# Trunk: S5 scan, window pooling, GLU, short convolution, output projection

A Trainium2 kernel in Tile, and a series of changes to it. Each change is traced through the code, then its result is given.

The kernel keeps activations transposed, with features on partitions and T = 1024 positions along the free dimension, and splits the fp32 operands of its projections into high and low `F32R` parts so that a product is three matmuls. Three projections use seven block products in place of eight: `Pair` objects do this for the GLU and the short convolution, and the final loop over `t` in `range(NS)` does it for the output projection in the order `JT`. That loop takes block columns of `y2d` into `big` and into `td0` and `td1`, weight blocks of `scout` into `raw` and the `t` slots, and adds the PSUM banks into output tiles in the `HB` slots. Work is placed by hand in lists keyed by step: step t runs `j_post(t - 1)`, then `j_pre[t]`, then `j_mm(t)`. Waits follow from the order in which the code reads and writes the tiles, DRAM tiles such as `y2d` included.

## The inputs

The reference program's inputs, by name, type and shape:

~~~text
x: float32 [1, 1024, 1024]
norm_g: float32 [2, 1024]
final_g: float32 [1024]
ev_w_in: float32 [1, 1024, 4096]
ev_w_out: float32 [1, 2048, 1024]
s5_a_re: float32 [1, 64, 64]
s5_a_im: float32 [1, 64, 64]
s5_log_dt: float32 [1, 64]
s5_b_re: float32 [1, 64, 64, 16]
s5_b_im: float32 [1, 64, 64, 16]
s5_c_re: float32 [1, 64, 16, 64]
s5_c_im: float32 [1, 64, 16, 64]
s5_d: float32 [1, 1024]
s5_w_glu: float32 [1, 1024, 2048]
s5_b_glu: float32 [1, 2048]
pool_w: float32 [1, 4, 256, 256]
pool_scale: float32 [1, 1024]
sc_w_in: float32 [1, 1024, 8192]
sc_conv_w: float32 [1, 3, 2048]
sc_conv_b: float32 [1, 2048]
sc_w_out: float32 [1, 2048, 1024]
~~~

## The kernel

This version passes the check below. Parts that the changes do not touch are left out, as marked.

~~~python
import math
from contextlib import ExitStack
import concourse.bass as bass
import concourse.tile as tile
from concourse import mybir
from concourse._compat import with_exitstack
F32 = mybir.dt.float32
F32R = mybir.dt.float32r
I32 = mybir.dt.int32
AF = mybir.ActivationFunctionType
ALU = mybir.AluOpType
P = 128
T = 1024
D = 1024
NK = D // P
NG = 64
NH = 16
NJ = 8
NC = 128
EPS = 1e-6
MAGIC = 12582912.0
@with_exitstack
def trunk(ctx: ExitStack, tc: tile.TileContext, a: dict, out: bass.AP):
    nc = tc.nc
    ctx.enter_context(tc.manual_schedule())
    cp = ctx.enter_context(tc.tile_pool(name="cp", bufs=1))
    ap_ = ctx.enter_context(tc.tile_pool(name="actp", bufs=1))
    wp = ctx.enter_context(tc.tile_pool(name="wp", bufs=2))
    sp = ctx.enter_context(tc.tile_pool(name="sp", bufs=1))
    dp = ctx.enter_context(tc.tile_pool(name="dp", bufs=1, space=bass.MemoryType.DRAM))
    ps_acc = ctx.enter_context(tc.tile_pool(name="ps_acc", bufs=3, space=bass.MemoryType.PSUM))
    ps_aux = ctx.enter_context(tc.tile_pool(name="ps_aux", bufs=2, space=bass.MemoryType.PSUM))
    V, A, G, PE, S = nc.vector, nc.scalar, nc.gpsimd, nc.tensor, nc.sync
    LD = nc.scalar
    ctr = [0]
    def slot(tag, shape, dtype=F32):
        ctr[0] += 1
        return sp.tile(shape, dtype, tag=tag, name=f"{tag}_{ctr[0]}")
    def blk(t):
        return t.rearrange("p (j c) -> p j c", j=NJ)
    vec = cp.tile([P, 112], F32, name="vec")
# ... lines 42 to 45 left out
    def acc_tile():
        ctr[0] += 1
        return ps_acc.tile([P, T], F32, tag="acc", name=f"acc_{ctr[0]}")
    def aux_tile():
        ctr[0] += 1
        return ps_aux.tile([P, 512], F32, tag="aux", name=f"aux_{ctr[0]}")
    act = {}
    def act_slot(k, shape):
        ctr[0] += 1
        return ap_.tile(shape, F32R, tag=f"a{k}", name=f"a{k}_{ctr[0]}")
    def act_tiles(k, shape=(T,)):
        t = act_slot(k, [P, 2, *shape])
        act[k] = (t[:, 0], t[:, 1])
        return act[k]
    def split_to(h, l, src, scale=None, e=None):
        if scale is None:
            A.activation(h, src, AF.Copy)
            (e or V).tensor_tensor(out=l, in0=src, in1=h, op=ALU.subtract)
        else:
            A.activation(h, src, AF.Copy, scale=scale)
            V.scalar_tensor_tensor(out=l, in0=src, scalar=scale, in1=h, op0=ALU.mult, op1=ALU.subtract)
    units = []
    class Unit:
        def __init__(self, src, mm, evac=None, cols=T, fetch=None):
            self.src, self.mm, self.evac, self.cols, self.fetch = src, mm, evac, cols, fetch
    def load(u):
        ctr[0] += 1
        u.raw = wp.tile([P, T], F32, tag="raw", name=f"raw_{ctr[0]}")
        LD.dma_start(u.raw[:, : u.cols], u.src)
    def wsplit(u):
        ctr[0] += 1
        u.hi = wp.tile([P, T], F32R, tag="whi", name=f"whi_{ctr[0]}")
        u.lo = wp.tile([P, T], F32R, tag="wlo", name=f"wlo_{ctr[0]}")
        c = u.cols
        split_to(u.hi[:, :c], u.lo[:, :c], u.raw[:, :c])
# ... lines 81 to 89 left out
    def spread(work, n):
        done = 0
        for i in range(n):
            upto = (i + 1) * len(work) // n
            yield work[done:upto]
            done = upto
    def mm_full(u, work):
        u.acc = acc_tile()
        places = spread(work, NK - 1)
        for k in range(NK):
            if k:
                for f in next(places):
                    f()
            mm_k(u, u.acc, k, k == 0, k == NK - 1, act[k])
    pre, mids, post = {}, {}, {}
    def at(d, s, f):
        d.setdefault(s, []).append(f)
# ... lines 107 to 125 left out
        def rows():
            dg = dst()
            for i in range(0, n, 512):
                w = min(512, n - i)
                ps = aux_tile()
                PE.matmul(ps[:, :w], lhsT=ones, rhs=dg[:, i : i + w], start=True, stop=True)
                A.activation(dg[:, i : i + w], ps[:, :w], AF.Copy)
        return [small, rows]
    rs = {}
    ud = [dp.tile([P, NJ, NC], F32, name=f"ud{k}") for k in range(NK)]
    yd = [dp.tile([P, NJ, NC], F32, name=f"yd{k}") for k in range(NK)]
    sgad = [dp.tile([P, T], F32, name=f"sgad{k}") for k in range(NK)]
    ybd = [dp.tile([P, T], F32, name=f"ybd{k}") for k in range(NK)]
    hpd = [dp.tile([P, T], F32, name=f"hpd{k}") for k in range(NK)]
    y2d = dp.tile([16, P, T], F32, name="y2d")
    hrd = [dp.tile([P, T], F32, name=f"hrd{k}") for k in range(NK)]
    kd = dp.tile([NG, NH, 15, NH], F32, name="kd")
    md = dp.tile([P, NG, P], F32, name="md")
    con = cp.tile([P, 80], F32, name="con")
    ident = cp.tile([P, P], F32, name="ident")
    ones = cp.tile([P, P], F32, name="ones")
# ... lines 147 to 149 left out
    sgn = cp.tile([P, 1], F32, name="sgn")
    half_pi = cp.tile([P, 1], F32, name="half_pi")
# ... lines 152 to 154 left out
    rsm = cp.tile([P, 3, 8], F32, name="rsm")
    skip = cp.tile([P, NG], F32, name="skip")
    psch = cp.tile([P, 8], F32, name="psch")
    bgh = cp.tile([P, 8], F32, name="bgh")
    LR = slot("LR", [P, 2, NG, 8])
    lreW = cp.tile([P, 32], F32, name="lreW")
    limW = cp.tile([P, 2, 32], F32, name="limW")
    lre2 = cp.tile([P, 32], F32, name="lre2")
    lim2 = cp.tile([P, 2, 32], F32, name="lim2")
    fri = cp.tile([P, 2, NG], F32, name="fri")
    s5 = {}
    def s5_loads_small():
        s5["tmp"] = slot("td0", [P, 32, NG])
        S.dma_start(s5["tmp"][:, 0:4], a["s5s"])
# ... lines 169 to 177 left out
    def tt(e, o, x, y, op):
        e.tensor_tensor(out=o, in0=x, in1=y, op=op)
    def ts(e, o, x, s1, op0, s2=None, op1=None):
        if s2 is None:
            e.tensor_scalar(out=o, in0=x, scalar1=s1, scalar2=None, op0=op0)
        else:
            e.tensor_scalar(out=o, in0=x, scalar1=s1, scalar2=s2, op0=op0, op1=op1)
    LN2HI = 0.693359375
    LN2LO = -2.12194440e-4
    EXPC = [1.0 / math.factorial(n) for n in range(2, 8)]
# ... lines 188 to 209 left out
    TWO_PI = 2.0 * math.pi
# ... lines 211 to 213 left out
    def cmul(e, ore, oim, ar, ai, br, bi, t):
        tt(e, t, ai, bi, ALU.mult)
        tt(e, ore, ar, br, ALU.mult)
        tt(e, ore, ore, t, ALU.subtract)
        tt(e, t, ai, br, ALU.mult)
        tt(e, oim, ar, bi, ALU.mult)
        tt(e, oim, oim, t, ALU.add)
    def s5_tables():
# ... lines 222 to 245 left out
        L = lambda ri, r0, r1: LR[:, ri, :, r0:r1]
# ... lines 247 to 279 left out
    def s5_skip():
        t = slot("t9", [P, NG, NH])
        tt(V, t, mask.unsqueeze(1).to_broadcast([P, NG, NH]), skip.unsqueeze(2).to_broadcast([P, NG, NH]), ALU.mult)
        tt(V, s5["K"], s5["K"], t, ALU.add)
# ... lines 284 to 298 left out
    IW = P + NH
    def z_ic():
        s5["IC"] = [slot(f"td{i}", [P, 8, IW]) for i in range(2)]
        for t in s5["IC"]:
            A.activation(t[:, :, 0:P], ident.unsqueeze(1).to_broadcast([P, 8, P]), AF.Copy)
    def z_build(k):
        gs = slice(8 * k, 8 * k + 8)
        Z = slot(f"t{2 + k % 2}", [P, 8, NH, NJ])
# ... lines 307 to 327 left out
    def u_load(k, tag):
        t = slot(tag, [P, 8, NC])
        LD.dma_start(t, ud[k].rearrange("(g h) j c -> (h j) g c", g=8))
        s5["U"][k] = t
    def x_work(k):
        def piece(q):
            W, U = s5["W"], s5["U"][k]
# ... lines 335 to 344 left out
    def s5_kd():
        z = slot("t9", [P, 8, 112])
        V.memset(z, 0.0)
        S.dma_start(kd.rearrange("g h s x -> (g h) (s x)")[:, 128:240].rearrange("(p e) x -> p e x", e=8), z)
        for j in range(NJ):
            S.dma_start(kd[:, :, j, :].rearrange("g h x -> h g x"), s5["K"][j::NJ])
        for j in range(NJ):
            S.dma_start(md[j::NJ].rearrange("h g m -> h g m"), kd[:, :, j : j + 8, :].rearrange("g h s x -> h g (s x)"))
# ... lines 353 to 359 left out
        def product(x, f, first):
            if first:
                tmp["t"] = slot("t9", [P, 2, 8, NC // 2])[:, :, :, 0:n]
            tt(V, tmp["t"], x, f, ALU.mult)
        take = lambda: tt(V, dst, dst, tmp["t"], ALU.add)
        return [lambda: product(src, re, True), take, lambda: product(src[:, ::-1], im, False), take]
    def s5_scan():
        W = s5["W"]
# ... lines 368 to 391 left out
    def mi_load(pk):
        Mi = slot(f"td{pk % 2}", [P, 16, P])
        S.dma_start(Mi, md[:, 16 * pk : 16 * pk + 16])
        s5["Mi", pk] = Mi
# ... lines 396 to 413 left out
    def y_store(k):
        dst = yd[k].rearrange("(g h) j c -> h j g c", g=8)
        for i in range(NJ):
            S.dma_start(dst[:, NJ - 1 - i], s5["Y", k][NH * i : NH * i + NH])
    def evac_ua(m):
        def f(u):
            t = slot("t0", [P, T])
            tt(V, t, u.acc, rs["t"], ALU.mult)
            S.dma_start(ud[m].rearrange("p j c -> p (j c)"), t)
        return f
    def silu2(g, acc, th=None):
        th = acc if th is None else th
        tt(V, g, acc, rs["t"], ALU.mult)
        A.activation(th, g, AF.Tanh, scale=0.5)
        V.scalar_tensor_tensor(out=g, in0=th, scalar=1.0, in1=g, op0=ALU.add, op1=ALU.mult)
    def evac_ga(m):
        def f(u):
            g = slot(f"t{m % 2}", [P, T])
            silu2(g, u.acc)
            if m == 6:
                rs["sga"] = g
            else:
                S.dma_start(sgad[m], g)
        return f
    def shift_add(o, x, s):
        tt(V, o[:, s * P :], x[:, s * P :], x[:, : T - s * P], ALU.add) if s < 8 else None
        ob, xb = blk(o), blk(x)
        tt(V, ob[:, 0:s, 1:], xb[:, 0:s, 1:], xb[:, 8 - s : 8, 0 : P - 1], ALU.add)
        V.tensor_copy(ob[:, 0:s, 0:1], xb[:, 0:s, 0:1])
    pl = {}
    def evac_ub(m):
        gi, kk = m // 2, m % 2
        def f(u):
            w = 2 << gi
            x = slot(f"t{kk}", [P, T])
            tt(V, x, u.acc, rs["t"], ALU.mult)
            cur = x
            for lv in range(gi + 1):
                o = slot(f"t{2 + lv % 2}", [P, T])
                shift_add(o, cur, 1 << lv)
                cur = o
            p = slot("t4", [P, T])
            V.scalar_tensor_tensor(out=p, in0=cur, scalar=1.0 / w, in1=x, op0=ALU.mult, op1=ALU.subtract)
            iv = invc[:, 16 * gi : 16 * gi + 16].rearrange("p (j c) -> p j c", c=2)
            pb, xb, cbk = blk(p), blk(x), blk(cur)
            tt(V, pb[:, :, 0:2], cbk[:, :, 0:2], iv, ALU.mult)
            tt(V, pb[:, :, 0:2], pb[:, :, 0:2], xb[:, :, 0:2], ALU.subtract)
            if kk == 0:
                pl["h"] = slot("td0", [P, 2, T], F32R)
                pl["l"] = slot("td1", [P, 2, T], F32R)
            split_to(pl["h"][:, kk], pl["l"][:, kk], p)
        return f
    def evac_gb(m):
        def f(u):
            g = slot(f"t{5 + m % 2}", [P, T])
            silu2(g, u.acc, slot("t7", [P, T]))
            pl["g", m % 2] = g
        return f
    def mm_pool(u, work):
        u.accs = []
        for d in range(2):
            acc = acc_tile()
            for k in range(2):
                mm_k(u, acc, k, k == 0, k == 1, (pl["h"][:, k], pl["l"][:, k]), wk=2 * d + k)
            u.accs.append(acc)
    def evac_pool(gi):
        def f(u):
            for d in range(2):
                m = 2 * gi + d
                y = slot("t8" if d == 0 else "t4", [P, T])
                V.scalar_tensor_tensor(out=y, in0=u.accs[d], scalar=psch[:, m : m + 1], in1=pl["g", d],
                                       op0=ALU.mult, op1=ALU.mult)
                S.dma_start(ybd[m], y)
        return f
    D_ = {}
    def fetch(name, m, tags, src):
        def f():
            t = D_[name, m] = slot(tags[m % len(tags)], [P, T])
            LD.dma_start(t, src(m))
        return f
    def evac_fb(m):
        def f(u):
            x = D_["x", m]
            tt(V, x, u.acc, x, ALU.add)
            S.dma_start(hpd[m], x)
        return f
    HB = ("LR", "C1", "B1", "B2", "C2", "t8", "K", "t7")
    H0, H1 = slice(0, 512), slice(512, T)
    PARTS = {1: ("A11", "B11"), 6: ("S2", "T2"), 7: ("S3", "T3"), 5: ("S1", "T1"),
             2: ("A12", "B21"), 4: ("A22", "T4"), 3: ("S4", "B22")}
    ORDER = (1, 6, 7, 5, 2, 4, 3)
    op_ = {}
    def op_tiles(name):
        if name in ("B11", "T2"):
            if name == "B11":
                op_["big"] = slot("big", [P, 4, 4, 512], F32R)
            i = 0 if name == "B11" else 2
            op_[name] = (op_["big"][:, i], op_["big"][:, i + 1])
        elif name == "B21":
            op_[name] = tuple(slot(f"td{i}", [P, 4, 512], F32R) for i in range(2))
        else:
            i = 2 * ("T3", "T1", "T4", "B22").index(name)
            op_[name] = (act_slot(i, [P, 4, 512]), act_slot(i + 1, [P, 4, 512]))
    def op_split(name, k, src, scale=None, e=None):
        if k == 0:
            op_tiles(name)
        h, l = op_[name]
        split_to(h[:, k], l[:, k], src, scale, e)
    wring, bring = [0], [0, [None] * 3, None]
    class Pair:
        def __init__(self, i, src, name, out, late, fetch=None):
            self.i, self.src, self.name, self.out, self.late, self.fetch = i, src, name, out, late, fetch
            self.bank, self.w, self.done = {}, {}, set()
        def load(self):
            self.raw = []
            for j in range(2):
                ctr[0] += 1
                t = slot(f"t{j}", [P, T]) if self.i % 2 else wp.tile([P, T], F32, tag="raw", name=f"raw_{ctr[0]}")
                LD.dma_start(t, self.src[j])
                self.raw.append(t)
            r0, r1 = self.raw
            self.a = {"A11": r0[:, H0], "A12": r0[:, H1], "A21": r1[:, H0], "A22": r1[:, H1]}
        def sums(self, i):
# ... lines 537 to 539 left out
            if i == 6:
                st = slot(f"t{2 + self.i % 2}", [P, 2, 512])
                a["S1"], a["S2"] = st[:, 0], st[:, 1]
                tt(G, a["S1"], a["A21"], a["A22"], ALU.add)
                tt(G, a["S2"], a["S1"], a["A11"], ALU.subtract)
            elif i == 7:
                a["S3"] = a["A11"]
                tt(G, a["S3"], a["A11"], a["A21"], ALU.subtract)
            else:
                a["S4"] = a["S2"]
                tt(G, a["S4"], a["A12"], a["S2"], ALU.subtract)
        def split(self, i):
            ctr[0] += 1
            t = wp.tile([P, 2, 512], F32R, tag=("whi", "wlo")[wring[0] % 2], name=f"ws_{ctr[0]}")
            wring[0] += 1
            self.w[i] = t
            split_to(t[:, 0], t[:, 1], self.a[PARTS[i][0]])
        def mm(self, i):
            r = bring[0] % 6
# ... lines 559 to 562 left out
            bring[0] += 1
            h, l = op_[PARTS[i][1]]
            w = self.w[i]
            for k in range(4):
                w1, w2 = w[:, 0, k * P : k * P + P], w[:, 1, k * P : k * P + P]
                for j, (wt, x) in enumerate(((w1, h), (w1, l), (w2, h))):
                    PE.matmul(bank, lhsT=wt, rhs=x[:, k], start=k == 0 and j == 0, stop=k == 3 and j == 2)
        def post(self, i):
            bk = self.bank[i]
            if i == 1:
                self.o = [self.out(0), None]
                A.activation(self.o[0][:, H0], bk, AF.Copy)
            elif i == 6:
                tt(V, self.o[0][:, H1], self.o[0][:, H0], bk, ALU.add)
                if 2 in self.done:
                    self.first()
            elif i == 2:
                if 6 in self.done:
                    self.first()
            elif i == 7:
                self.o[1] = self.out(1)
                tt(V, self.o[1][:, H0], self.o[0][:, H1], bk, ALU.add)
            elif i == 5:
                tt(V, self.o[1][:, H1], self.o[1][:, H0], bk, ALU.add)
                tt(V, self.o[0][:, H1], self.o[0][:, H1], bk, ALU.add)
            elif i == 4:
                tt(V, self.o[1][:, H0], self.o[1][:, H0], bk, ALU.add)
                if self.fetch:
# ... lines 591 to 593 left out
            self.done.add(i)
            return self.late(self.o) if i == 3 else []
        def first(self):
            tt(V, self.o[0][:, H0], self.o[0][:, H0], self.bank[2], ALU.add)
    START = {"glu": (1, 6, 2, 7, 5, 4, 3), "sc": (1, 2, 6, 7, 5, 4, 3)}
    BANKS = {"glu": ((0, 0), (1, 0), (2, 0), (0, 1), (1, 1), (2, 1)), "sc": ((0, 0), (1, 0), (2, 0), (2, 1), (0, 1), (1, 1))}
    def sequence(pairs, kind):
        st = [(pairs[j], i) for i in START[kind][:5] for j in range(2)]
        st += [(pairs[j], i) for j, i in ((0, 4), (0, 3), (1, 4), (1, 3))]
        return st + [(p, i) for p in pairs[2:] for i in ORDER]
    def run_pairs(pairs, kind, work, pework, tail):
# ... lines 605 to 609 left out
        loads = {seq.index((p, 3)) - 1: pairs[p.i + 2] for p in pairs[:-2]}
        for t, (p, i) in enumerate(seq):
            for f in work.get(t, []):
                f()
# ... lines 614 to 633 left out
    def begin_pairs(pairs, kind):
        seq = sequence(pairs, kind)
        for p, i in seq[:2]:
            p.split(i)
        for p, i in seq[:4]:
            p.sums(i)
    def glu_pair(m):
        def out(j):
            t = slot(HB[m] if j else ("t9", "t6")[m % 2], [P, T])
            if j:
                D_["ya", m] = t
            return t
        def fetch():
            D_["sga", m] = slot(f"t{4 + m % 2}", [P, T])
            LD.dma_start(D_["sga", m], sgad[m])
        def late(o):
            s, y = D_["sga", m], o[1]
            return [
# ... lines 652 to 659 left out
        def f(u):
            x = D_["hp", m]
            h = D_["h", m] = slot(HB[m], [P, T])
            tt(V, h, u.acc, x, ALU.add)
            S.dma_start(hrd[m], h)
            if m == 0:
                ss2["a"] = slot("t6", [P, T])
                A.activation(ss2["a"], h, AF.Square)
            else:
                q = slot(f"t{4 + m % 2}", [P, T])
                A.activation(q, h, AF.Square)
                tt(G, ss2["a"], ss2["a"], q, ALU.add)
        return f
    def fa_half(m, hs):
# ... lines 674 to 681 left out
        if hs is H1:
            S.dma_start(hrd[m], h)
    def ss_half(m, hs):
        tt(V, ss2["a"][:, hs], ss2["a"][:, hs], ss2["q"][:, m % 2], ALU.add)
    def mm_halves(hs):
        def f(u, work):
            places = spread(work, 15)
            us = [units[idx["fa", m]] for m in (6, 7)]
            for i, u in enumerate(us):
                if hs is H0:
                    u.acc = acc_tile()
                for k in range(NK):
                    if i or k:
                        for g in next(places):
                            g()
                    h, l = act[k]
                    w1, w2 = u.hi[:, k * P : k * P + P], u.lo[:, k * P : k * P + P]
                    for j, (w, x) in enumerate(((w1, h), (w1, l), (w2, h))):
                        PE.matmul(u.acc[:, hs], lhsT=w, rhs=x[:, hs], start=k == 0 and j == 0, stop=k == NK - 1 and j == 2)
        return f
    H_ = {}
    def x_pair(i):
        def late(v):
            H_["t"] = [None, None]
            c = H_["c"]
            def start(j):
                t = H_["t"][j] = slot(HB[2 + j], [P, T])
                n = 2 * i + j
                A.activation(t, v[j], AF.Identity, bias=cb[:, n : n + 1], scale=cw[2][:, n : n + 1])
            def tap(j, s):
                n = 2 * i + j
# ... lines 713 to 718 left out
            return [lambda: tt(G, v[1], v[1], c[1], ALU.mult), lambda: tt(V, v[0], v[0], c[0], ALU.mult),
                    lambda: start(0), lambda: tap(0, 1), lambda: tap(0, 2),
                    lambda: start(1), lambda: tap(1, 1), lambda: tap(1, 2)]
        return late
    def g_pair(i):
        def late(g):
            def one(j):
                th = slot(f"t{4 + j}", [P, T])
                A.activation(th, g[j], AF.Tanh, scale=0.5)
                V.scalar_tensor_tensor(out=g[j], in0=th, scalar=1.0, in1=g[j], op0=ALU.add, op1=ALU.mult)
                tt(G, H_["t"][j], H_["t"][j], g[j], ALU.mult)
            return [lambda: one(0), lambda: None, lambda: one(1)]
        return late
    def b_pair(i):
        def late(b):
            def one(j):
                tt(V, b[j], b[j], H_["t"][j], ALU.mult)
                S.dma_start(y2d[2 * i + j], b[j])
            return [lambda: one(0), lambda: one(1)]
        return late
    SC = (("c", 32, lambda i: lambda o: [], ("t9", HB[0])), ("x", 0, x_pair, ("t6", HB[1])),
          ("g", 48, g_pair, (HB[4], HB[5])), ("b", 16, b_pair, (HB[6], HB[7])))
    def sc_pair(i, j):
        key, base, kind, tags = SC[j]
        def out(r):
            if r == 0:
                H_[key] = [None, None]
            t = H_[key][r] = slot(tags[r], [P, T])
            return t
        return Pair(4 * i + j, (scin[base + 2 * i], scin[base + 2 * i + 1]), (key, i), out, kind(i))
    J_ = {"T": {}, "o": {}, "w": {}, "raw": {}, "h": {}, "bank": {}, "ring": 0, "acc": [None] * 3}
    JT = (1, 5, 7, 6, 4, 2, 3)
    JO = {0: (HB[0], HB[1]), 1: (HB[4], HB[5]), 2: (HB[2], HB[3]), 3: (HB[6], HB[7])}
    def y2_load(o, n0, n, hs):
        S.dma_start(o, y2d[n0 : n0 + n, :, hs].rearrange("n p t -> p n t"))
    def x_load(k, hs):
        if "x" not in J_:
            J_["x"] = slot("big", [P, 8, T])
        y2_load(J_["x"][:, 2 * k : 2 * k + 2, hs], 2 * k, 2, hs)
    def b21_load(k):
        y2_load(J_["x"][:, 2 * k : 2 * k + 2, H1], 8 + 2 * k, 2, H0)
    def y22_load(k):
        if k % 2 == 0:
            J_["y22", k // 2] = slot(f"td{k // 2}", [P, 4, 512])
        y2_load(J_["y22", k // 2][:, 2 * (k % 2) : 2 * (k % 2) + 2], 8 + 2 * k, 2, H1)
    def x0(n):
        return J_["x"][:, n, H0]
    def x1(n):
        return J_["x"][:, n, H1]
    def b22(n):
        return J_["y22", n // 4][:, n % 4]
    def jb_sum(i, n, e):
        if i == 5:
            tt(e, x0(n), x1(n), x0(n), ALU.subtract)
        elif i == 7:
            tt(e, x1(n), x1(n), b22(n), ALU.subtract)
        elif i == 6:
            tt(e, x0(n), b22(n), x0(n), ALU.subtract)
    def neg(t):
        A.activation(t, t, AF.Copy, scale=-1.0)
    def plus(t, src):
        G.dma_start(t, src, accum_op=ALU.add)
    def t4_sum(k):
        x = J_["x"][:, 2 * k : 2 * k + 2, H0]
        neg(x)
        plus(x, y2d[8 + 2 * k : 10 + 2 * k, :, H0].rearrange("n p t -> p n t"))
    def b22_load(k):
        y2_load(J_["x"][:, 2 * k : 2 * k + 2, H0], 8 + 2 * k, 2, H1)
    def jb_split(i, n):
        if n % 2 == 0:
            J_["B", i, n // 2] = act_tiles(4 * (JT.index(i) % 2) + n // 2, (2, 512))
        h, l = J_["B", i, n // 2]
        src = {1: x0, 5: x0, 7: x1, 6: x0, 4: x0, 2: x1, 3: x0}[i](n)
        split_to(h[:, n % 2], l[:, n % 2], src, 0.5)
    JS = ("t9", "t6", "t4", "t5")
    def jw_load(w):
        i, p = JT[w // 4], w % 4
        ctr[0] += 1
        if i == 1:
            t = J_["S", p] = slot(JS[p], [P, T])
        elif i == 5 and p > 1:
            t = slot(f"t{p - 2}", [P, T])
        else:
            t = wp.tile([P, T], F32, tag="raw", name=f"raw_{ctr[0]}")
        J_["raw", w] = t
        S.dma_start(t, scout[{1: 2 * p, 5: 2 * p + 1, 4: 9 + 2 * p, 2: 8 + 2 * p}[i]])
    def jw_sum(w):
        i, p = JT[w // 4], w % 4
        t = J_["raw", w] if i == 5 else J_["S", p]
        if i in (7, 3):
            neg(t)
        plus(t, scout[{5: 9 + 2 * p, 7: 2 * p + 1, 6: 9 + 2 * p, 3: 8 + 2 * p}[i]])
    def jw_split(w):
        i, p = JT[w // 4], w % 4
        if i == 3 and p > 1:
            t = slot(f"td{p - 2}", [P, 2, T], F32R)
            h, l = t[:, 0], t[:, 1]
        else:
            ctr[0] += 1
            h = wp.tile([P, T], F32R, tag="whi", name=f"whi_{ctr[0]}")
            l = wp.tile([P, T], F32R, tag="wlo", name=f"wlo_{ctr[0]}")
        J_["w", w] = (h, l)
        split_to(h, l, J_["S", p] if i in (1, 7, 6, 3) else J_["raw", w])
    def j_slot(t):
        if t < 24:
            return JT[t // 4], t % 4, slice(0, 512)
        return 3, t % 4, quarter((t - 24) // 4)
    def quarter(q):
        return slice(256 * q, 256 * q + 256)
    def j_mm(t, mid):
        i, p, c = j_slot(t)
        r = J_["ring"] % 6
        if r < 3:
            J_["acc"][r] = acc_tile()
        bank = J_["bank", t] = J_["acc"][r % 3][:, (H0, H1)[r // 3]][:, : c.stop - c.start]
        J_["ring"] += 1
        wh, wl = J_["w", min(t, 24 + t % 4)]
        for n in range(8):
            for f in mid.get(n, []):
                f()
            h, l = J_["B", i, n // 2]
            w1, w2 = wh[:, n * P : n * P + P], wl[:, n * P : n * P + P]
            for j, (w, x) in enumerate(((w1, h), (w1, l), (w2, h))):
                PE.matmul(bank, lhsT=w, rhs=x[:, n % 2, c], start=n == 0 and j == 0, stop=n == 7 and j == 2)
    def j_post(t):
        i, p, c = j_slot(t)
        bk = J_["bank", t]
        if i == 1:
            J_["o", p] = [slot(g, [P, T]) for g in JO[p]]
        o = J_["o", p]
        q = [o[0][:, H0], o[0][:, H1], o[1][:, H0], o[1][:, H1]]
        if i == 1:
            A.activation(q[0], bk, AF.Copy)
        elif i == 3:
            tt(V, q[1][:, c], q[1][:, c], bk, ALU.add)
        else:
            for d, x in {5: ((1, 0),), 7: ((3, 1), (2, 0)), 6: ((1, 1), (2, 2), (3, 3)), 4: ((2, 2),), 2: ((0, 0),)}[i]:
                tt(V, q[d], q[x], bk, ALU.add)
    def res_add(m):
        plus(J_["o", m // 2][m % 2], hrd[m])
    def j_sq2(p):
        o = J_["o", p][1]
        if p == 0:
            J_["ss"] = slot("t1", [P, T])
            A.activation(J_["ss"], o, AF.Square)
        else:
            J_["sq"] = slot("t0", [P, T])
            A.activation(J_["sq"], o, AF.Square)
            tt(V, J_["ss"], J_["ss"], J_["sq"], ALU.add)
        A.activation(o, o, AF.Copy, scale=gf[:, 2 * p + 1 : 2 * p + 2])
    def j_sq(p, c, last=False):
        o, n = J_["o", p][0][:, c], c.stop - c.start
        sq = slot(("t9" if c.start == 512 else "t6") if last else ("t0", "t2", "t3")[p % 3], [P, 512])[:, :n]
        A.activation(sq, o, AF.Square)
        if last:
            J_["sq"] = sq
        else:
            tt(V, J_["ss"][:, c], J_["ss"][:, c], sq, ALU.add)
        if not last:
            A.activation(o, o, AF.Copy, scale=gf[:, 2 * p : 2 * p + 1])
    def j_rms(c, last):
        def sums():
            if "rs" not in J_:
                J_["rs"] = slot("rs", [P, T])
            return [J_["ss"][:, c]] + ([J_["sq"]] if last else [])
        return rms_work(sums, lambda: J_["rs"][:, c], c.stop - c.start)
    def j_norm(m, c, e, last=False):
        o, r = J_["o", m // 2][m % 2][:, c], J_["rs"][:, c]
        if last:
            V.scalar_tensor_tensor(out=o, in0=o, scalar=gf[:, m : m + 1], in1=r, op0=ALU.mult, op1=ALU.mult)
        else:
            tt(e, o, o, r, ALU.mult)
        S.dma_start(out[m, :, c], o)
    def at_q(q):
        return slice(512 + 256 * q, 768 + 256 * q)
    win, wout, glu, scin, scout, pw = a["win"], a["wout"], a["glu"], a["scin"], a["scout"], a["pw"]
    idx = {}
    def add(name, u):
        idx[name] = len(units)
        units.append(u)
    for m in range(8):
        add(("ua", m), Unit(win[m], mm_full, evac_ua(m)))
# ... lines 901 to 915 left out
    for m in range(8):
        half = {6: H0, 7: H1}.get(m)
        add(("fa", m), Unit(wout[m], mm_halves(half) if half else mm_full, None if half else evac_fa(m),
                            fetch=fetch("hp", m, ("t2", "t3"), lambda m: hpd[m]) if m < 7 else None))
# ... lines 920 to 922 left out
    def w_alloc():
        s5["W"] = slot("big", [P, 2, 32, NC])
        odd_work.extend(s5_step(i, True) for i in range(4))
        even_work.extend(s5_step(i, False) for i in range(4))
    def at_mid(s, work):
        mids.setdefault(s, []).extend(work)
    at(pre, 4, s5_b)
    UT = ("t7", "t8")
# ... lines 931 to 943 left out
    at_mid(10, [lambda i=i: odd_work[3][i]() for i in range(4)])
    for i, m in enumerate((("gb", 6), ("gb", 7), ("ga", 2), ("ga", 3))):
        at_mid(idx[m], [lambda i=i, j=j: even_work[i][j]() for j in range(4)])
    at(post, 9, s5_skip)
    at(pre, 10, s5_kd)
    at(post, 10, s5_scan)
    def c2_load():
        s5["C2"] = slot("C2", [P, NG, NH])
        S.dma_start(s5["C2"], a["cswap"])
        ts(G, s5["C2"], s5["C2"], -1.0, ALU.mult)
# ... lines 954 to 962 left out
    def yb_load(k):
        h, l = act_tiles(k)
        D_["yb", k] = l.bitcast(F32)
        S.dma_start(D_["yb", k], ybd[k])
    def yb_split(k):
        split_to(*act[k], D_["yb", k])
    def y_load(ks):
        for k in ks:
            D_["y", k] = slot(HB[k], [P, T])
            S.dma_start(D_["y", k], yd[k].rearrange("p j c -> p (j c)"))
    def tmps():
        D_["tmp"] = [slot(f"t{4 + i}", [P, 2, 512]) for i in range(2)]
    def tmp(k):
        return D_["tmp"][k // 2][:, k % 2]
    def y_ops(k):
        y0, y1 = D_["y", k], D_["y", k + 4]
        return [
            lambda: (op_split("B11", k, y0[:, H0], 0.5), tt(G, tmp(k), y1[:, H1], y0[:, H1], ALU.subtract)),
            lambda: (op_split("B21", k, y1[:, H0], 0.5), tt(V, y0[:, H0], y0[:, H0], tmp(k), ALU.add)),
            lambda: (op_split("T2", k, y0[:, H0], 0.5), tt(G, y0[:, H1], y1[:, H1], y0[:, H0], ALU.subtract)),
            lambda: tt(G, y1[:, H0], y1[:, H0], y0[:, H0], ALU.subtract),
        ]
    def next_ya(ks):
        for k in ks:
            h, l = act_tiles(k)
            split_to(h, l, D_["ya", k], 0.25)
    g7 = idx["fb", 0] - 1
    at_mid(g7, [lambda k=k: (yb_load(k), yb_split(k - 3) if k > 2 else None) for k in range(7)])
# ... lines 991 to 1006 left out
    def first_of(s):
        load(units[s])
        load(units[s + 1])
    glu_tail = {1: [lambda: first_of(fa0)], 4: [lambda: next_ya((0, 1))], 5: [lambda: wsplit(units[fa0]), lambda: next_ya((2, 3))]}
    f6, f7a = idx["fa", 6], idx["fa", 7]
    def h_part(k, hs, gain=True, e=V):
        h, r = D_["h", k][:, hs], rs["t"][:, hs]
        if gain:
            V.scalar_tensor_tensor(out=h, in0=h, scalar=g2[:, k : k + 1], in1=r, op0=ALU.mult, op1=ALU.mult)
        else:
            tt(e, h, h, r, ALU.mult)
    def h_gain():
        for k in range(6):
            h = D_["h", k][:, H1]
            A.activation(h, h, AF.Copy, scale=g2[:, k : k + 1])
    def h_b11():
        for k in range(5):
            if k < 4:
                h_part(k, H0)
            if k:
                op_split("B11", k - 1, D_["h", k - 1][:, H0])
    def h_b21(k):
        op_split("B21", k, D_["h", k + 4][:, H0], e=V if k % 2 else G)
    def h_diff(k):
        x, y = D_["h", k + 4][:, H1], D_["h", k][:, H1]
        if k < 2:
            tt(G, tmp(k), x, y, ALU.subtract)
        else:
            V.scalar_tensor_tensor(out=tmp(k), in0=x, scalar=g2[:, k + 4 : k + 5], in1=y, op0=ALU.mult, op1=ALU.subtract)
    def h_t2():
        for k in range(4):
# ... lines 1038 to 1044 left out
    def h_t1(k):
        h_part(k + 4, H1, k > 1, G)
        tt(G, D_["h", k][:, H1], D_["h", k + 4][:, H1], D_["h", k][:, H0], ALU.subtract)
    def h_t4(k):
        tt(G, D_["h", k + 4][:, H0], D_["h", k + 4][:, H0], D_["h", k][:, H0], ALU.subtract)
    def rs_new():
        rs["t"] = slot("rs", [P, T])
    rms2 = [rms_work(lambda hs=hs: [ss2["a"][:, hs]], lambda hs=hs: rs["t"][:, hs], 512) for hs in (H0, H1)]
    def placed(n, d):
        return [lambda i=i: [f() for f in d.get(i, [])] for i in range(n)]
    at(pre, f6, fetch("hp", 7, ("t2", "t3"), lambda m: hpd[m]))
    at_mid(f6, placed(15, {3: [lambda: (sc_pairs[0].load(), sc_pairs[1].load())], 6: [h_gain],
# ... lines 1057 to 1060 left out
                            9: [lambda: ss_half(6, H1), lambda: begin_pairs(sc_pairs, "sc")]}))
    sc_work = {0: [lambda: fa_half(7, H1), lambda: h_part(4, H0), lambda: ss_half(7, H1), lambda: h_part(5, H0)],
               1: [lambda: h_b21(0), lambda: h_part(6, H0), lambda: h_b21(1), lambda: h_part(7, H0),
                   lambda: h_diff(2), lambda: h_b21(2), lambda: h_b21(3)],
               3: [lambda: h_diff(3)],
               4: [h_t2]}
    for k in range(4):
        at(sc_work, 5, lambda k=k: op_split("T3", k, tmp(k)))
        at(sc_work, 6, lambda k=k: h_t1(k))
        at(sc_work, 7, lambda k=k: op_split("T1", k, D_["h", k][:, H1]))
        at(sc_work, 7, lambda k=k: h_t4(k))
        at(sc_work, 8, lambda k=k: op_split("T4", k, D_["h", k + 4][:, H0]))
        at(sc_work, 9, lambda k=k: op_split("B22", k, D_["h", k + 4][:, H1]))
    sc_pe = {1: [rms2[1][0]], 3: [rms2[1][1]]}
    sc_tail = {-2: [lambda: jw_load(0), lambda: jw_load(1)],
               2: [lambda: [x_load(k, H0) for k in range(4)], lambda: jw_load(4)],
               3: [lambda: jw_load(2), lambda: [x_load(k, H1) for k in range(4)]],
               4: [lambda: [jb_split(1, n) for n in range(4)], lambda: jw_load(5)],
               5: [lambda: jw_split(0), lambda: [jb_split(1, n) for n in range(4, 8)], lambda: jw_load(3),
                   lambda: jw_load(6), lambda: jw_load(7), lambda: jw_sum(4)]}
    j_pre, j_mid = {}, {}
    NS = 32
    for w in range(1, 28):
        at(j_pre, {26: 18, 27: 20}.get(w, w - 1), lambda w=w: jw_split(w))
    for x in range(6):
        i = JT[x + 1]
        for n in range(8):
            if x == 0:
                at(j_pre, n // 2, lambda i=i, n=n: jb_sum(i, n, V))
            at(j_pre, 4 * x + n // 2, lambda i=i, n=n: jb_split(i, n))
    for x in (1, 2):
        for n in range(8):
            at(j_pre, 4 * x + n // 2 - 1, lambda i=JT[x + 1], n=n: jb_sum(i, n, V))
    for k in range(4):
        at(j_pre, 1 + (k + 1) // 2, lambda k=k: y22_load(k))
        at(j_pre, 9 + k, lambda k=k: t4_sum(k))
        at(j_pre, 12 + k, lambda k=k: b21_load(k))
        at(j_pre, 16 + k, lambda k=k: b22_load(k))
    for p in range(4):
        if p:
            at(j_pre, p // 2, lambda p=p: jw_sum(4 + p))
        at(j_pre, 3 + p, lambda p=p: jw_sum(8 + p))
        at(j_pre, 8 + p, lambda p=p: jw_sum(12 + p))
        at(j_pre, 13 + p, lambda p=p: jw_sum(24 + p))
        at(j_pre, 13 + p, lambda p=p: jw_load(16 + p))
        at(j_pre, 17 + p, lambda p=p: jw_load(20 + p))
        at(j_pre, 14 + p, lambda p=p: res_add(2 * p + 1))
        at(j_pre, 18 + p, lambda p=p: res_add(2 * p))
        at(j_pre, 18 + p, lambda p=p: j_sq2(p))
        at(j_pre, 22 + p, lambda p=p: j_sq(p, H0))
    rH, rQ = j_rms(H0, False), [j_rms(at_q(q), True) for q in range(2)]
    j_mid[26] = {4: [rH[0]]}
    j_mid[27] = {7: [rH[1]]}
    for m in range(8):
        at(j_pre, 28 + m // 2, lambda m=m: j_norm(m, H0, G if m % 2 else V))
    for q in range(2):
        for p in range(4):
            at(j_pre, 25 + 4 * q + p, lambda q=q, p=p: j_sq(p, at_q(q), p == 3))
    j_mid[29] = {4: [rQ[0][0]]}
    j_mid[30] = {7: [rQ[0][1]]}
    def norm_q(q):
        c = at_q(q)
        j_norm(6, c, V, True)
        for m, e in ((7, G), (0, V), (1, V), (2, G), (3, V), (4, V), (5, G)):
            j_norm(m, c, e)
    at(j_pre, 31, lambda: norm_q(0))
    xs = slot("big", [P, NK, T])
    for i in range(3):
        ctr[0] += 1
        u = units[i]
        if i < 2:
            u.raw = wp.tile([P, T], F32, tag="raw", name=f"raw_{ctr[0]}")
            u.hi = wp.tile([P, T], F32R, tag="whi", name=f"whi_{ctr[0]}")
            u.lo = wp.tile([P, T], F32R, tag="wlo", name=f"wlo_{ctr[0]}")
        else:
            u.raw, u.hi, u.lo = slot("t0", [P, T]), slot("t1", [P, T], F32R), slot("td1", [P, T], F32R)
    def x_in(k, n0=0, n1=T):
        S.dma_start(xs[:, k, n0:n1], a["xT"][k, :, n0:n1])
    def w_in(i, c0, c1):
        S.dma_start(units[i].raw[:, c0:c1], win[i, :, c0:c1])
    def x_split(k, n0=0, n1=T):
        h, l = act_tiles(k) if n0 == 0 else act[k]
        g = g1[:, k : k + 1]
        A.activation(h[:, n0:n1], xs[:, k, n0:n1], AF.Copy, scale=g)
        V.scalar_tensor_tensor(out=l[:, n0:n1], in0=xs[:, k, n0:n1], scalar=g, in1=h[:, n0:n1],
                               op0=ALU.mult, op1=ALU.subtract)
    def w_split(i, c0, c1):
        u = units[i]
        split_to(u.hi[:, c0:c1], u.lo[:, c0:c1], u.raw[:, c0:c1])
    ssq = slot("t8", [P, T])
    def sq_x(k):
        if k == 0:
            A.activation(ssq, xs[:, k], AF.Square)
        else:
            q = slot(f"t{6 + k % 2}", [P, T])
            A.activation(q, xs[:, k], AF.Square)
            tt(V, ssq, ssq, q, ALU.add)
    warm = cp.tile([P, 1], F32, name="warm")
# ... lines 1159 to 1203 left out
    for k, i in order:
        if (k, i) == (6, 0):
            rw[0]()
        elif (k, i) == (6, 1):
            wsplit(units[3])
        elif (k, i) == (7, 1):
            rw[1]()
            A.activation(warm, ones[:, 0:1], AF.Tanh)
        mm_k(units[i], units[i].acc, k, k == 0, k == NK - 1, act[k])
    def steps(s0, s1, first, early=False):
        for s in range(s0, s1):
            u = units[s]
            if s == s0 and early:
                first()
            if s + 1 < s1:
# ... lines 1219 to 1223 left out
            if s == s0:
                if not early:
                    first()
            elif units[s - 1].evac:
                units[s - 1].evac(units[s - 1])
            for f in pre.get(s, []):
                f()
            u.mm(u, mids.get(s, []))
            for f in post.get(s, []):
                f()
    N = len(units)
# ... lines 1235 to 1237 left out
    def first_fa():
        late = end()
        for k in range(5, 8):
            for f in late[:3] if k == 7 else []:
                f()
            next_ya((k,))
    steps(fa0, N, first_fa, True)
    end2 = run_pairs(sc_pairs, "sc", sc_work, sc_pe, sc_tail)
    late = []
    for t in range(NS):
        if t:
            j_post(t - 1)
        else:
            late = end2()
        for f in j_pre.get(t, []):
            f()
        if t in (1, 2):
            late[t - 1]()
        j_mm(t, j_mid.get(t, {}))
    j_post(NS - 1)
    for f in j_pre[NS] + rQ[1]:
        f()
    norm_q(1)
def kernel(**inputs):
    import numpy as np
    import concourse.bacc as bacc
    from concourse.bass_utils import run_bass_kernel_spmd
    x = {k: np.asarray(v) for k, v in inputs.items()}
    f32 = np.float32
    def units_of(w):
        k, m = w.shape
        return np.ascontiguousarray(w.reshape(k // P, P, m // P, P).transpose(2, 1, 0, 3)).reshape(m // P, P, k)
    def cols(v):
        return v.reshape(-1, P).T
    A_, B_ = x["s5_a_re"][0], x["s5_a_im"][0]
# ... lines 1273 to 1294 left out
    arrays = {
# ... lines 1296 to 1308 left out
        "scin": units_of(x["sc_w_in"][0]),
        "scout": np.concatenate([units_of(x["sc_w_out"][0][:D]), units_of(x["sc_w_out"][0][D:])], axis=0),
    }
    arrays = {k: np.ascontiguousarray(v) for k, v in arrays.items()}
    nc = bacc.Bacc("TRN2", target_bir_lowering=False, num_devices=1)
    aps = {k: nc.dram_tensor(f"in_{k}", v.shape, mybir.dt.from_np(v.dtype), kind="ExternalInput").ap()
           for k, v in arrays.items()}
    out = nc.dram_tensor("out_t", (NK, P, T), F32, kind="ExternalOutput").ap()
# ... lines 1317 to 1322 left out
~~~

## The check

Each version is built for the chip and then run in the instruction-level simulator with its race detector on. The run must end, and the outputs must be finite and agree with the reference within bounds. A version can fail by a data race (a PSUM bank conflict among them), a semaphore race, a deadlock, NaN or inf, wrong values, a read of memory that it has not written, or a refusal by the build. The simulator fills memory that was never written with NaN and refuses most reads of bytes that still belong to an earlier tile. Tile gives a tile its slot at its first write; tiles of one tag take their slots in the order in which the code first writes them, while other ready work may be reordered; a deadlock over slots is found when the kernel is built.

## Change 1, to the kernel above

~~~diff
--- before.py
+++ after.py
@@ -788,26 +788,33 @@
         if n % 2 == 0:
             J_["B", i, n // 2] = act_tiles(4 * (JT.index(i) % 2) + n // 2, (2, 512))
         h, l = J_["B", i, n // 2]
-        src = {1: x0, 5: x0, 7: x1, 6: x0, 4: x0, 2: x1, 3: x0}[i](n)
+        src = {1: x0, 5: x0, 7: x1, 6: x0, 4: x0, 2: x1, 3: b22}[i](n)
         split_to(h[:, n % 2], l[:, n % 2], src, 0.5)
     JS = ("t9", "t6", "t4", "t5")
     def jw_load(w):
         i, p = JT[w // 4], w % 4
-        ctr[0] += 1
-        if i == 1:
-            t = J_["S", p] = slot(JS[p], [P, T])
-        elif i == 5 and p > 1:
-            t = slot(f"t{p - 2}", [P, T])
-        else:
-            t = wp.tile([P, T], F32, tag="raw", name=f"raw_{ctr[0]}")
-        J_["raw", w] = t
-        S.dma_start(t, scout[{1: 2 * p, 5: 2 * p + 1, 4: 9 + 2 * p, 2: 8 + 2 * p}[i]])
+        src = {1: (2 * p,), 5: (2 * p + 1, 9 + 2 * p), 7: (2 * p + 1,), 6: (9 + 2 * p,), 4: (9 + 2 * p,),
+               2: (8 + 2 * p,), 3: (8 + 2 * p,)}[i]
+        r = J_["raw", w] = []
+        for j, m in enumerate(src):
+            ctr[0] += 1
+            if i == 1:
+                t = J_["S", p] = slot(JS[p], [P, T])
+            elif i == 5 and p % 2:
+                t = slot(f"t{j}", [P, T])
+            else:
+                t = wp.tile([P, T], F32, tag="raw", name=f"raw_{ctr[0]}")
+            S.dma_start(t, scout[m])
+            r.append(t)
     def jw_sum(w):
         i, p = JT[w // 4], w % 4
-        t = J_["raw", w] if i == 5 else J_["S", p]
-        if i in (7, 3):
-            neg(t)
-        plus(t, scout[{5: 9 + 2 * p, 7: 2 * p + 1, 6: 9 + 2 * p, 3: 8 + 2 * p}[i]])
+        r = J_["raw", w]
+        if i == 5:
+            tt(G, r[0], r[0], r[1], ALU.add)
+        elif i == 7:
+            tt(G, J_["S", p], J_["S", p], r[0], ALU.subtract)
+        elif i in (6, 3):
+            tt(G, J_["S", p], r[0], J_["S", p], ALU.subtract)
     def jw_split(w):
         i, p = JT[w // 4], w % 4
         if i == 3 and p > 1:
@@ -818,7 +825,7 @@
             h = wp.tile([P, T], F32R, tag="whi", name=f"whi_{ctr[0]}")
             l = wp.tile([P, T], F32R, tag="wlo", name=f"wlo_{ctr[0]}")
         J_["w", w] = (h, l)
-        split_to(h, l, J_["S", p] if i in (1, 7, 6, 3) else J_["raw", w])
+        split_to(h, l, J_["S", p] if i in (1, 7, 6, 3) else J_["raw", w][0])
     def j_slot(t):
         if t < 24:
             return JT[t // 4], t % 4, slice(0, 512)
@@ -854,8 +861,12 @@
         else:
             for d, x in {5: ((1, 0),), 7: ((3, 1), (2, 0)), 6: ((1, 1), (2, 2), (3, 3)), 4: ((2, 2),), 2: ((0, 0),)}[i]:
                 tt(V, q[d], q[x], bk, ALU.add)
+    def res_load(m):
+        J_["h", m] = slot(f"t{2 + m // 2 % 2}", [P, T])
+        S.dma_start(J_["h", m], hrd[m])
     def res_add(m):
-        plus(J_["o", m // 2][m % 2], hrd[m])
+        o = J_["o", m // 2][m % 2]
+        tt(G, o, o, J_["h", m], ALU.add)
     def j_sq2(p):
         o = J_["o", p][1]
         if p == 0:
@@ -1073,39 +1084,36 @@
         at(sc_work, 9, lambda k=k: op_split("B22", k, D_["h", k + 4][:, H1]))
     sc_pe = {1: [rms2[1][0]], 3: [rms2[1][1]]}
     sc_tail = {-2: [lambda: jw_load(0), lambda: jw_load(1)],
-               2: [lambda: [x_load(k, H0) for k in range(4)], lambda: jw_load(4)],
-               3: [lambda: jw_load(2), lambda: [x_load(k, H1) for k in range(4)]],
-               4: [lambda: [jb_split(1, n) for n in range(4)], lambda: jw_load(5)],
-               5: [lambda: jw_split(0), lambda: [jb_split(1, n) for n in range(4, 8)], lambda: jw_load(3),
-                   lambda: jw_load(6), lambda: jw_load(7), lambda: jw_sum(4)]}
+               1: [lambda: jw_load(4)],
+               2: [lambda: jw_load(2), lambda: [x_load(k, H0) for k in range(4)]],
+               3: [lambda: jw_load(3), lambda: [x_load(k, H1) for k in range(4)]],
+               4: [lambda: [jb_split(1, n) for n in range(4)]],
+               5: [lambda: jw_split(0), lambda: [jb_split(1, n) for n in range(4, 8)], lambda: jw_load(5)]}
     j_pre, j_mid = {}, {}
     NS = 32
+    for w in range(4, 28):
+        at(j_pre, w - 2, lambda w=w: jw_sum(w))
     for w in range(1, 28):
-        at(j_pre, {26: 18, 27: 20}.get(w, w - 1), lambda w=w: jw_split(w))
+        at(j_pre, w - 1, lambda w=w: jw_split(w))
+    for w in range(6, 28):
+        at(j_pre, w - 3, lambda w=w: jw_load(w))
     for x in range(6):
         i = JT[x + 1]
         for n in range(8):
             if x == 0:
-                at(j_pre, n // 2, lambda i=i, n=n: jb_sum(i, n, V))
+                at(j_pre, n // 2, lambda i=i, n=n: jb_sum(i, n, G if n % 2 else V))
             at(j_pre, 4 * x + n // 2, lambda i=i, n=n: jb_split(i, n))
-    for x in (1, 2):
+    for x in range(1, 6):
         for n in range(8):
-            at(j_pre, 4 * x + n // 2 - 1, lambda i=JT[x + 1], n=n: jb_sum(i, n, V))
+            at(j_pre, 4 * x + n // 2 - 1, lambda i=JT[x + 1], n=n: jb_sum(i, n, G if i == 4 or n % 2 else V))
     for k in range(4):
-        at(j_pre, 1 + (k + 1) // 2, lambda k=k: y22_load(k))
-        at(j_pre, 9 + k, lambda k=k: t4_sum(k))
-        at(j_pre, 12 + k, lambda k=k: b21_load(k))
-        at(j_pre, 16 + k, lambda k=k: b22_load(k))
+        at(j_pre, 1 + k // 2, lambda k=k: y22_load(k))
+        at(j_pre, 5 + k, lambda k=k: b21_load(k))
     for p in range(4):
-        if p:
-            at(j_pre, p // 2, lambda p=p: jw_sum(4 + p))
-        at(j_pre, 3 + p, lambda p=p: jw_sum(8 + p))
-        at(j_pre, 8 + p, lambda p=p: jw_sum(12 + p))
-        at(j_pre, 13 + p, lambda p=p: jw_sum(24 + p))
-        at(j_pre, 13 + p, lambda p=p: jw_load(16 + p))
-        at(j_pre, 17 + p, lambda p=p: jw_load(20 + p))
+        at(j_pre, 12 + p, lambda p=p: res_load(2 * p + 1))
         at(j_pre, 14 + p, lambda p=p: res_add(2 * p + 1))
-        at(j_pre, 18 + p, lambda p=p: res_add(2 * p))
+        at(j_pre, 17 + p, lambda p=p: res_load(2 * p))
+        at(j_pre, 19 + p, lambda p=p: res_add(2 * p))
         at(j_pre, 18 + p, lambda p=p: j_sq2(p))
         at(j_pre, 22 + p, lambda p=p: j_sq(p, H0))
     rH, rQ = j_rms(H0, False), [j_rms(at_q(q), True) for q in range(2)]
@@ -1251,8 +1259,9 @@
             late = end2()
         for f in j_pre.get(t, []):
             f()
-        if t in (1, 2):
-            late[t - 1]()
+        for f in late:
+            f()
+        late = []
         j_mm(t, j_mid.get(t, {}))
     j_post(NS - 1)
     for f in j_pre[NS] + rQ[1]:
~~~

The output projection's factor sums move from accumulating DMAs to loads plus on-chip adds and subtracts under a new schedule, and the last pair's late work runs at step 0. Two things are to be checked: whether `jb_sum` forms the operands of products 7 and 4 that the new `jw_sum` signs and schedule require, and whether `y22_load(3)` follows both final stores into `y2d`.

`J_["S", p]` holds `scout[2 * p]` from `jw_load(p)`. For product 7 the new `jw_sum` runs `tt(G, J_["S", p], J_["S", p], r[0], ALU.subtract)`, which is `scout[2 * p]` minus `scout[2 * p + 1]`; the old code negated first and then added, giving the opposite sign. `jb_sum` still forms `x1(n)` minus `b22(n)`. One factor is flipped and the other is not, so product 7 is negated, while `j_post` still adds it into `q[3]` and `q[2]`.

For product 4, `jb_sum` is placed at steps 11 to 14 but has branches only for 5, 7 and 6, so it emits nothing, and `t4_sum` is no longer placed. `jb_split` at 12 to 15 therefore splits product 6's operand again, without the block that `b21_load` fetched. This second error reaches `q[2]` later, since `JT` puts 7 before 4.

`y22_load(3)` is at step 1 + 3 // 2 = 2 and reads `y2d[14]` and `y2d[15]`, which `late` stores at step 0. That order holds. The odd output tiles are summed wrongly.

Verdict: it gives wrong values.

Result: the version gave wrong values.

~~~text
output 0 (1, 1024, 1024): relative error 7.868e-02 (under 2e-2 is asked for); farthest at (0, 0, 199): -97.46461486816406 for -17.877605438232422
~~~

## Change 2, to the kernel above

~~~diff
--- before.py
+++ after.py
@@ -1251,8 +1251,9 @@
             late = end2()
         for f in j_pre.get(t, []):
             f()
-        if t in (1, 2):
-            late[t - 1]()
+        for f in late:
+            f()
+        late = []
         j_mm(t, j_mid.get(t, {}))
     j_post(NS - 1)
     for f in j_pre[NS] + rQ[1]:
~~~

The late work that `end2()` returns is now all issued at step 0, before the first `j_mm`, instead of one item in each of steps 1 and 2. Two things are to be checked: whether `b[j]` and `H_["t"]` hold their final values when that work runs at step 0, and whether `late` holds exactly that work and runs only once.

`Pair.post` returns `self.late(self.o)` only `if i == 3`, and `ORDER`, which `sequence` gives to every pair after the first two, ends in 3. The list therefore appears only with the last post into `b[j]`. In the kernel above its entries run at steps 1 and 2. The work they now overtake is `j_mm(0)` and `j_mm(1)`, `j_post(0)` and `j_post(1)`, and `j_pre[1]` and `j_pre[2]`. These write PSUM, weight and operand splits, the sums in `t0` and `t1`, `big`, `y22` tiles, and outputs in `HB[0]` and `HB[4]`. `b[j]` sits in `HB[6]` and `HB[7]`, `H_["t"]` in `HB[2]` and `HB[3]`, so both hold the same values at step 0.

`late` is `[]` before the loop and becomes `end2()` at t = 0. `b_pair` returns `[lambda: one(0), lambda: one(1)]`, the entries that `late[0]` and `late[1]` named. The loop calls both, then `late = []` leaves nothing for steps 1 to 31, so each in-place multiply happens once. `y22_load(3)`, at step 1 + 4 // 2 = 3, still follows both stores.

Verdict: it passes the check.

Result: the version passed the check.

## Change 3, on top of change 2

This one passes the check and is taken as given; later changes start from it.

~~~diff
--- before.py
+++ after.py
@@ -771,43 +771,42 @@
         if i == 5:
             tt(e, x0(n), x1(n), x0(n), ALU.subtract)
         elif i == 7:
-            tt(e, x1(n), x1(n), b22(n), ALU.subtract)
+            tt(e, x1(n), b22(n), x1(n), ALU.subtract)
         elif i == 6:
             tt(e, x0(n), b22(n), x0(n), ALU.subtract)
-    def neg(t):
-        A.activation(t, t, AF.Copy, scale=-1.0)
-    def plus(t, src):
-        G.dma_start(t, src, accum_op=ALU.add)
-    def t4_sum(k):
-        x = J_["x"][:, 2 * k : 2 * k + 2, H0]
-        neg(x)
-        plus(x, y2d[8 + 2 * k : 10 + 2 * k, :, H0].rearrange("n p t -> p n t"))
-    def b22_load(k):
-        y2_load(J_["x"][:, 2 * k : 2 * k + 2, H0], 8 + 2 * k, 2, H1)
+        elif i == 4:
+            tt(e, x0(n), x1(n), x0(n), ALU.subtract)
     def jb_split(i, n):
         if n % 2 == 0:
             J_["B", i, n // 2] = act_tiles(4 * (JT.index(i) % 2) + n // 2, (2, 512))
         h, l = J_["B", i, n // 2]
-        src = {1: x0, 5: x0, 7: x1, 6: x0, 4: x0, 2: x1, 3: x0}[i](n)
+        src = {1: x0, 5: x0, 7: x1, 6: x0, 4: x0, 2: x1, 3: b22}[i](n)
         split_to(h[:, n % 2], l[:, n % 2], src, 0.5)
     JS = ("t9", "t6", "t4", "t5")
     def jw_load(w):
         i, p = JT[w // 4], w % 4
-        ctr[0] += 1
-        if i == 1:
-            t = J_["S", p] = slot(JS[p], [P, T])
-        elif i == 5 and p > 1:
-            t = slot(f"t{p - 2}", [P, T])
-        else:
-            t = wp.tile([P, T], F32, tag="raw", name=f"raw_{ctr[0]}")
-        J_["raw", w] = t
-        S.dma_start(t, scout[{1: 2 * p, 5: 2 * p + 1, 4: 9 + 2 * p, 2: 8 + 2 * p}[i]])
+        src = {1: (2 * p,), 5: (2 * p + 1, 9 + 2 * p), 7: (2 * p + 1,), 6: (9 + 2 * p,), 4: (9 + 2 * p,),
+               2: (8 + 2 * p,), 3: (8 + 2 * p,)}[i]
+        r = J_["raw", w] = []
+        for j, m in enumerate(src):
+            ctr[0] += 1
+            if i == 1:
+                t = J_["S", p] = slot(JS[p], [P, T])
+            elif i == 5 and p % 2:
+                t = slot(f"t{j}", [P, T])
+            else:
+                t = wp.tile([P, T], F32, tag="raw", name=f"raw_{ctr[0]}")
+            S.dma_start(t, scout[m])
+            r.append(t)
     def jw_sum(w):
         i, p = JT[w // 4], w % 4
-        t = J_["raw", w] if i == 5 else J_["S", p]
-        if i in (7, 3):
-            neg(t)
-        plus(t, scout[{5: 9 + 2 * p, 7: 2 * p + 1, 6: 9 + 2 * p, 3: 8 + 2 * p}[i]])
+        r = J_["raw", w]
+        if i == 5:
+            tt(G, r[0], r[0], r[1], ALU.add)
+        elif i == 7:
+            tt(G, J_["S", p], J_["S", p], r[0], ALU.subtract)
+        elif i in (6, 3):
+            tt(G, J_["S", p], r[0], J_["S", p], ALU.subtract)
     def jw_split(w):
         i, p = JT[w // 4], w % 4
         if i == 3 and p > 1:
@@ -818,7 +817,7 @@
             h = wp.tile([P, T], F32R, tag="whi", name=f"whi_{ctr[0]}")
             l = wp.tile([P, T], F32R, tag="wlo", name=f"wlo_{ctr[0]}")
         J_["w", w] = (h, l)
-        split_to(h, l, J_["S", p] if i in (1, 7, 6, 3) else J_["raw", w])
+        split_to(h, l, J_["S", p] if i in (1, 7, 6, 3) else J_["raw", w][0])
     def j_slot(t):
         if t < 24:
             return JT[t // 4], t % 4, slice(0, 512)
@@ -854,8 +853,12 @@
         else:
             for d, x in {5: ((1, 0),), 7: ((3, 1), (2, 0)), 6: ((1, 1), (2, 2), (3, 3)), 4: ((2, 2),), 2: ((0, 0),)}[i]:
                 tt(V, q[d], q[x], bk, ALU.add)
+    def res_load(m):
+        J_["h", m] = slot(f"t{2 + m // 2 % 2}", [P, T])
+        S.dma_start(J_["h", m], hrd[m])
     def res_add(m):
-        plus(J_["o", m // 2][m % 2], hrd[m])
+        o = J_["o", m // 2][m % 2]
+        tt(G, o, o, J_["h", m], ALU.add)
     def j_sq2(p):
         o = J_["o", p][1]
         if p == 0:
@@ -1073,39 +1076,36 @@
         at(sc_work, 9, lambda k=k: op_split("B22", k, D_["h", k + 4][:, H1]))
     sc_pe = {1: [rms2[1][0]], 3: [rms2[1][1]]}
     sc_tail = {-2: [lambda: jw_load(0), lambda: jw_load(1)],
-               2: [lambda: [x_load(k, H0) for k in range(4)], lambda: jw_load(4)],
-               3: [lambda: jw_load(2), lambda: [x_load(k, H1) for k in range(4)]],
-               4: [lambda: [jb_split(1, n) for n in range(4)], lambda: jw_load(5)],
-               5: [lambda: jw_split(0), lambda: [jb_split(1, n) for n in range(4, 8)], lambda: jw_load(3),
-                   lambda: jw_load(6), lambda: jw_load(7), lambda: jw_sum(4)]}
+               1: [lambda: jw_load(4)],
+               2: [lambda: jw_load(2), lambda: [x_load(k, H0) for k in range(4)]],
+               3: [lambda: jw_load(3), lambda: [x_load(k, H1) for k in range(4)]],
+               4: [lambda: [jb_split(1, n) for n in range(4)]],
+               5: [lambda: jw_split(0), lambda: [jb_split(1, n) for n in range(4, 8)], lambda: jw_load(5)]}
     j_pre, j_mid = {}, {}
     NS = 32
+    for w in range(4, 28):
+        at(j_pre, w - 2, lambda w=w: jw_sum(w))
     for w in range(1, 28):
-        at(j_pre, {26: 18, 27: 20}.get(w, w - 1), lambda w=w: jw_split(w))
+        at(j_pre, w - 1, lambda w=w: jw_split(w))
+    for w in range(6, 28):
+        at(j_pre, w - 3, lambda w=w: jw_load(w))
     for x in range(6):
         i = JT[x + 1]
         for n in range(8):
             if x == 0:
-                at(j_pre, n // 2, lambda i=i, n=n: jb_sum(i, n, V))
+                at(j_pre, n // 2, lambda i=i, n=n: jb_sum(i, n, G if n % 2 else V))
             at(j_pre, 4 * x + n // 2, lambda i=i, n=n: jb_split(i, n))
-    for x in (1, 2):
+    for x in range(1, 6):
         for n in range(8):
-            at(j_pre, 4 * x + n // 2 - 1, lambda i=JT[x + 1], n=n: jb_sum(i, n, V))
+            at(j_pre, 4 * x + n // 2 - 1, lambda i=JT[x + 1], n=n: jb_sum(i, n, G if i == 4 or n % 2 else V))
     for k in range(4):
-        at(j_pre, 1 + (k + 1) // 2, lambda k=k: y22_load(k))
-        at(j_pre, 9 + k, lambda k=k: t4_sum(k))
-        at(j_pre, 12 + k, lambda k=k: b21_load(k))
-        at(j_pre, 16 + k, lambda k=k: b22_load(k))
+        at(j_pre, 1 + k // 2, lambda k=k: y22_load(k))
+        at(j_pre, 5 + k, lambda k=k: b21_load(k))
     for p in range(4):
-        if p:
-            at(j_pre, p // 2, lambda p=p: jw_sum(4 + p))
-        at(j_pre, 3 + p, lambda p=p: jw_sum(8 + p))
-        at(j_pre, 8 + p, lambda p=p: jw_sum(12 + p))
-        at(j_pre, 13 + p, lambda p=p: jw_sum(24 + p))
-        at(j_pre, 13 + p, lambda p=p: jw_load(16 + p))
-        at(j_pre, 17 + p, lambda p=p: jw_load(20 + p))
+        at(j_pre, 12 + p, lambda p=p: res_load(2 * p + 1))
         at(j_pre, 14 + p, lambda p=p: res_add(2 * p + 1))
-        at(j_pre, 18 + p, lambda p=p: res_add(2 * p))
+        at(j_pre, 17 + p, lambda p=p: res_load(2 * p))
+        at(j_pre, 19 + p, lambda p=p: res_add(2 * p))
         at(j_pre, 18 + p, lambda p=p: j_sq2(p))
         at(j_pre, 22 + p, lambda p=p: j_sq(p, H0))
     rH, rQ = j_rms(H0, False), [j_rms(at_q(q), True) for q in range(2)]
~~~

## Change 4, on top of change 3

~~~diff
--- before.py
+++ after.py
@@ -1251,9 +1251,8 @@
             late = end2()
         for f in j_pre.get(t, []):
             f()
-        for f in late:
-            f()
-        late = []
+        if t in (1, 2):
+            late[t - 1]()
         j_mm(t, j_mid.get(t, {}))
     j_post(NS - 1)
     for f in j_pre[NS] + rQ[1]:
~~~

The two late items of the last pair return from step 0 to steps 1 and 2, each after that step's `j_pre` list. Two things are to be checked: whether both stores into `y2d[14]` and `y2d[15]` precede the `y22_load(3)` that reads them, and whether the `HB` slots holding `b[j]` and `H_["t"]` stay unclaimed by `j_post` until those items have run.

`late[0]` and `late[1]` are `one(0)` and `one(1)` of the last `b_pair`, which end in `S.dma_start(y2d[2 * i + j], b[j])` and store `y2d[14]` and `y2d[15]`. They run at t = 1 and t = 2, each after that step's `j_pre` list. `at(j_pre, 1 + k // 2, lambda k=k: y22_load(k))` puts `y22_load(3)` at 1 + 3 // 2 = 2, inside the list, and it reads two planes from 8 + 2 * 3 = 14. At that point the code has written the store of plane 14 but not that of plane 15. Of these two stores the load waits for the first; the second comes after it and must wait for the load.

`one(0)` and `one(1)` use `HB[2]`, `HB[3]`, `HB[6]` and `HB[7]`. `j_post` first writes `HB[0]` at step 1, `HB[4]` at step 2, `HB[2]` at step 3 and `HB[6]` at step 4; the odd outputs come with product 7, from step 9 on. That place holds.

The load of `b22(7)` thus reads DRAM that no store has written: NaN in the simulator.

Verdict: it produces NaN or inf.

Result: the version produced NaN or inf.

~~~text
NonfiniteError: y2d_119 has 65536 nan elements, 50%
~~~
